# A change to a kernel

A Trainium2 kernel in raw Bass. Each change is traced through the code before it is run; then its result is given, and at the end why.

## The inputs

From the reference program:

~~~python
D_MODEL = 1024
BATCH = 1
SEQ = 512
DEPTH = 2
DEC_BATCH = 8
DEC_SEQ = 4
PAST_LEN = 4096
PAGE_SIZE = 128
MIX_WIDTH = D_MODEL
H_GLA = 4
DV_GLA = (MIX_WIDTH // 2) // H_GLA
DK_GLA = DV_GLA // 2
GATE_RANK = 16
GATE_TEMP = 16.0
H_RET = 4
DK_RET = (MIX_WIDTH // 2) // H_RET
DV_RET = DK_RET
D_FF = ((8 * D_MODEL // 3 + 127) // 128) * 128
CHUNK = 64
ROPE_BASE = 10000.0
EPS = 1e-6
PROJ_SIZES = (H_GLA * DK_GLA, H_GLA * DK_GLA, H_GLA * DV_GLA, H_GLA * DV_GLA, GATE_RANK,
              H_RET * DK_RET, H_RET * DK_RET, H_RET * DV_RET, H_RET * DV_RET)
PROJ_COLS = sum(PROJ_SIZES)
kernel_name = "hymba_gla_retnet_macaron_step"
_drawn_inputs = setup_inputs
def setup_inputs(seed: int = 0) -> dict:
    key = jax.random.key(seed)
    ks = jax.random.split(key, 16)
    f = jnp.float32
    nrm = lambda k, shape, s: jax.random.normal(k, shape, f) * s
    return {
        "x_prompt": nrm(ks[0], (BATCH, SEQ, D_MODEL), 1.0),
        "x_sample": nrm(ks[1], (DEC_BATCH, DEC_SEQ, D_MODEL), 1.0),
        "state_gla": nrm(ks[2], (DEPTH, DEC_BATCH, H_GLA, DK_GLA, DV_GLA), 2.0),
        "state_ret": nrm(ks[3], (DEPTH, DEC_BATCH, H_RET, DK_RET, DV_RET), 2.0),
        "norm_g": 1.0 + nrm(ks[4], (DEPTH, 6, D_MODEL), 0.05),
        "w1_gu": nrm(ks[5], (DEPTH, D_MODEL, 2 * D_FF), D_MODEL ** -0.5),
        "w1_down": nrm(ks[6], (DEPTH, D_FF, D_MODEL), D_FF ** -0.5),
        "w2_gu": nrm(ks[7], (DEPTH, D_MODEL, 2 * D_FF), D_MODEL ** -0.5),
        "w2_down": nrm(ks[8], (DEPTH, D_FF, D_MODEL), D_FF ** -0.5),
        "w_in": nrm(ks[9], (DEPTH, D_MODEL, PROJ_COLS), D_MODEL ** -0.5),
        "w_a2": nrm(ks[10], (DEPTH, GATE_RANK, H_GLA * DK_GLA), GATE_RANK ** -0.5),
        "b_a": nrm(ks[11], (DEPTH, H_GLA * DK_GLA), 0.1),
        "gn_gla": 1.0 + nrm(ks[12], (DEPTH, H_GLA * DV_GLA), 0.05),
        "gn_ret": 1.0 + nrm(ks[13], (DEPTH, H_RET * DV_RET), 0.05),
        "w_out": nrm(ks[14], (DEPTH, MIX_WIDTH, D_MODEL), MIX_WIDTH ** -0.5),
    }
def setup_inputs(seed=0):
    import zlib
    import numpy as np
    out = dict(_drawn_inputs(seed))
    spreads = {}
    factors = {}
    for name, (base, spread) in spreads.items():
        noise = np.random.default_rng([zlib.crc32(name.encode()), seed]).standard_normal(out[name].shape)
        drawn = base * np.exp(spread * noise) if base else spread * noise
        out[name] = __import__('jax').numpy.asarray(drawn.astype(out[name].dtype))
    for name, factor in factors.items():
        out[name] = (out[name] * factor).astype(out[name].dtype)
    return out
~~~

## The kernel

This version passes the check below. Parts that the changes do not touch are left out, as marked.

~~~python
from contextlib import ExitStack
import concourse.bass as bass
from concourse import mybir
F32 = mybir.dt.float32
F32R = mybir.dt.float32r
U8 = mybir.dt.uint8
ALU = mybir.AluOpType
ACT = mybir.ActivationFunctionType
AX = mybir.AxisListType
P = 128
EPS = 1e-6
LN_EXP = "natural_log_exp_and_others"
GATE_TEMP = 16.0
SPLIT_SLOTS = 4
UNITS = 4
UNIT_KT = 8
CH = 128
# ... lines 18 to 31 left out
def trunk_kernel(nc, x_prompt, x_sample, state_gla, state_ret, norm_g, w1_gu, w1_down, w2_gu, w2_down,
# ... lines 33 to 36 left out
    TP, D = x_prompt.shape[1:]
# ... lines 38 to 48 left out
    NCH = TP // CH
# ... lines 50 to 65 left out
    RET_K = RET_Q + HR * DKR
    RET_V = RET_K + HR * DKR
    RET_G = RET_V + HR * DV
    IN_GROUPS = (("qk_a", 0), ("q_r", RET_Q), ("k_r", RET_K), ("v_a", GLA_V), ("v_r", RET_V),
                 ("g_a", GLA_G), ("g_r", RET_G))
    NIN = 1 + UNITS * len(IN_GROUPS)
    UP_GROUPS, DOWN_GROUPS, OUT_GROUPS = KF // 2, KD, KD // UNITS
    UP = (0, UP_GROUPS + DOWN_GROUPS + len(IN_GROUPS) + OUT_GROUPS)
    DOWN = (UP[0] + UP_GROUPS, UP[1] + UP_GROUPS)
    WIN = DOWN[0] + DOWN_GROUPS
    WOUT = WIN + len(IN_GROUPS)
    GROUPS = DOWN[1] + DOWN_GROUPS
    NL = len(LEVELS)
    SCAN_SLOT = 5
    STEPS = ["q", "k"] + list(range(NL))
    STEP_SLOTS = [6, 8, 10, 12, 14, 15, 16, 17, 18, 19]
    DIFF_SLOT = dict(zip(STEP_SLOTS, STEPS))
    PROD_SLOT = dict(zip(STEP_SLOTS[1:], STEPS))
    SCORE_SLOT = {t + 1: s for t, s in PROD_SLOT.items() if s not in ("q", "k")}
    SCORE_SLOT.update({21: NL, 22: NL + 1})
    TAKE_SLOT = {t + 1: n for t, n in SCORE_SLOT.items()}
    DIAG_SLOT = STEP_SLOTS[-1] + 1
    ROT0 = 1 + UNITS
    V_LAST = 5 * UNITS
    G0 = V_LAST + 1
    S = NCH
    QUADS = P // TS
    KR, KG = HR * P, QT * P
    IN_ORDER = (1, 2, 3, 0) + tuple(range(4, NIN))
    IN_BANK = [6, 0, 2, 4] + [2 * (t % 2) for t in range(4, NIN)]
# ... lines 96 to 102 stand in the diff
    BACK_BANKS = ((2, 3), (5, 7), (1, 3), (5, 7), (1, 3))
    BACK_S_AT = 6
    DELTAS_BEHIND = {1: (0, 1), 2: (2, 3), 3: (4,), 4: (5, 6), 5: (7,)}
    UPDATE_ORDER = tuple(range(HG, HA)) + tuple(range(HG))
    with ExitStack() as ctx:
        def sb(name, shape, dt=F32):
            return ctx.enter_context(nc.sbuf_tensor(name, shape, dt))
        def sem(name):
            return ctx.enter_context(nc.semaphore(name))
        def sig(name, per_layer):
            return Signal(sem(name), per_layer)
        def overlay(*tensors):
            out = []
            with ExitStack() as place:
                for name, shape, dt in tensors:
                    out.append(place.enter_context(nc.sbuf_tensor(name, shape, dt)))
            return out
        x = sb("x", [P, KD, T])
        raw = sb("raw", [P, UNITS, UNIT_KT, P])
        w_hi = sb("w_hi", [P, SPLIT_SLOTS, UNIT_KT // 2, P], F32R)
        w_lo = sb("w_lo", [P, SPLIT_SLOTS, UNIT_KT // 2, P], F32R)
        cst = sb("cst", [P, consts.shape[1]])
        msk = sb("msk", [P, masks.shape[1]], U8)
        rstd_pre = sb("rstd_pre", [P, T])
        acc = sb("acc", [P, T])
        sq = sb("sq", [P, 2, T])
        tmp = sb("tmp", [P, 2, T])
        vecs = sb("vecs", [P, NV])
        chunk_decay = sb("chunk_decay", [P, QT, NCH + NS])
        s_gla = sb("s_gla", [P, 2, 2, QT, DV])
# ... lines 133 to 137 left out
        ret_state, gla_state, v_gla_s, v_split, k_split = overlay(
            ("ret_state", [P, HR, NS, DV], F32), ("gla_state", [P, QT, NS, DV], F32),
            ("v_gla_s", [TS, HG, P], F32), ("v_split", [P, HA, P], F32R),
            ("k_split", [P, HR * P + QT * P], F32R))
# ... lines 142 to 146 left out
        x_tok, vec_rows, mask_rows = overlay(("x_tok", [P, NCH + 1, D], F32), ("vec_rows", [P, P], F32),
                                             ("mask_rows", [P, masks.shape[1]], F32))
        y_tok, = overlay(("y_tok", [P, NCH + 1, D], F32))
        (qk_a, b_cum, e_buf, k_lvl, _, q_dec, k_dec, v_t, g_t, q_r, k_r, a_gla, a_gla_s, a_ret_s,
         w_a2_sb) = overlay(
# ... lines 152 to 158 left out
            ("a_gla", [P, 2, NCH, 2, CH], F32),
# ... lines 160 to 203 left out
        tables_loaded, masks_loaded, x_loaded = sem("tables_loaded"), sem("masks_loaded"), [sem(f"x_loaded{i}") for i in range(NCH)]
# ... lines 205 to 209 left out
        split_ready = [sem(f"split_ready{i}") for i in range(SPLIT_SLOTS)]
        split_used = [sem(f"split_used{i}") for i in range(SPLIT_SLOTS)]
# ... lines 212 to 237 left out
        NSTEP = NCH + 1
        turned, v_tok_ready, k_tok_ready = sig("turned", NSTEP + 1), sig("v_tok_ready", NCH), sig("k_tok_ready", NCH)
        qd_ready, q_zeroed, q_masked = sig("qd_ready", NCH - 1), sig("q_zeroed", 1), sig("q_masked", 1)
        ret_scores, a_ret_ready = sig("ret_scores", NSTEP), sig("a_ret_ready", NSTEP)
        state_delta, state_ready = sig("state_delta", NCH), sig("state_ready", NCH)
# ... lines 243 to 248 left out
        v_high, v_low = sig("v_high", 2), sig("v_low", 2)
        v_masked, s_delta, s_updated = sig("v_masked", HA), sig("s_delta", HA), sig("s_updated", HA)
# ... lines 251 to 260 left out
        def wait(eng, signal, l, i):
            eng.wait_ge(signal.sem, signal.at(l, i))
# ... lines 263 to 301 left out
        def _(sp):
            sp.dma_start(cst[:, 0:cc["cos"][0]], consts[:, 0:cc["cos"][0]]).then_inc(loaded, 16)
            for c_ in range(NCH // 2):
                sp.dma_start(x_tok[:, c_, :], x_prompt[0, c_ * P:(c_ + 1) * P, :]).then_inc(x_loaded[c_], 16)
            def unit(g, u, rows, kt):
                sp.wait_ge(split_ready[split_slot(u, 1)], 2 * g + (u // 2 + 1))
                sp.sem_inc(units_issued, 1)
# ... lines 309 to 318 left out
                with sp.Fori(0, DOWN_GROUPS) as m:
                    k_parts(l * GROUPS + DOWN[f] + m, w_down, l, bass.ds(m * P, P), DOWN_KT)
            with sp.Fori(0, DEPTH) as l:
                ffn(l, 0, w1_gu, w1_down)
                for j, (_, col) in enumerate(IN_GROUPS):
                    for u in range(UNITS):
                        unit(l * GROUPS + (WIN + j), u, w_in[l, :, col + u * P:col + (u + 1) * P], KD)
                for j in range(OUT_GROUPS):
                    for u in range(UNITS):
                        unit(l * GROUPS + (WOUT + j), u, w_out[l, :, j * (UNITS * P) + u * P:j * (UNITS * P) + (u + 1) * P], KD)
                    if j == 0:
                        sp.wait_ge(in_read.sem, l * NIN + NIN)
                        for h in range(HR):
                            sp.dma_start(ret_state[:, h, :, :], state_ret[l, :, h].rearrange("b k v -> k b v"))\
                                .then_inc(states_loaded, 16)
                        for q in range(QT):
                            sp.dma_start(gla_state[:, q, :, :], state_gla[l, :, 2 * q:2 * q + 2]
                                         .rearrange("b p k v -> (p k) b v")).then_inc(states_loaded, 16)
                ffn(l, 1, w2_gu, w2_down)
            y_rows = y_prompt[0].rearrange("(c p) d -> p c d", p=P)
            sp.wait_ge(y_copied, 4)
            sp.dma_start(y_rows[:, 0:2, :], y_tok[:, 0:2, :]).then_inc(stored, 16)
            sp.wait_ge(y_copied, 6)
            sp.dma_start(y_rows[:, 2:4, 0:W], y_tok[:, 2:4, 0:W]).then_inc(stored, 16)
            sp.wait_ge(y_copied_dve, 2)
            sp.dma_start(y_rows[:, 2:4, W:2 * W], y_tok[:, 2:4, W:2 * W]).then_inc(stored, 16)
            sp.wait_ge(y_copied, 7)
            sp.wait_ge(y_copied_dve, 3)
            sp.dma_start(y_sample.rearrange("b t d -> (b t) d"), y_tok[0:TS, NCH, :]).then_inc(stored, 16)
            sp.wait_ge(stored, 4 * 16)
# ... lines 349 to 359 stand in the diff
                    hi, lo = weight_place(u, half, k0, n, u in keep, own.get(u))
                    pool.wait_ge(hi_split, g * (2 * UNITS) + (i + 1))
                    pool.tensor_tensor(lo, raw[:, u, k0:k0 + n, :], hi.bitcast(F32), ALU.subtract)\
                        .then_inc(split_ready[split_slot(u, half)], 1)
            def spread_sample(l):
                wait(pool, in_read, l, NIN - 1)
                for n, src, dst in ((HA, v_t, v_spread), (HR, k_r, k_spread[:, 0:HR, :]), (QT, k_dec, k_spread[:, HR:HR + QT, :])):
                    o = pool.tensor_copy(dst.rearrange("p h (o t) -> p h o t", o=QUADS),
                                         src[:, :, TP:T].rearrange("p h (o t) -> p h o t", o=1).broadcast_to([P, n, QUADS, TS]))
                o.then_inc(rows_spread.sem, 1)
            def mask_queries(l):
                pool.wait_ge(tables_loaded, 16)
                wait(pool, o_ready, l, NCH - 2)
                pool.sem_inc(mask_begun, 1)
                pool.memset(acc[:, :], 0.0)
                pool.memset(v_tok[:, 0], 0.0).then_inc(q_zeroed.sem, 1)
                wait(pool, q_zeroed, l, 0)
                q_decay = c("q_decay").rearrange("p (h b t) -> p h b t", h=HR, b=1)[:, :, :, 0:DS]
                for n, src, dst in ((QT, q_dec, q_gla_s), (HR, q_r, q_ret_s)):
                    for b0, nb in ((0, NS - 1), (NS - 1, 1)):
                        t0, at, step_ = TP + b0 * DS, b0 * (TS + DS), (TS + DS if nb > 1 else DS)
                        scale = q_decay if n == HR else ones[:, 0:n * DS].rearrange("p (h b t) -> p h b t", h=n, b=1)
                        o = pool.tensor_tensor(
                            dst[:, :, at:at + nb * step_].rearrange("p h (b t) -> p h b t", b=nb)[:, :, :, 0:DS],
                            src[:, :, t0:t0 + nb * DS].rearrange("p h (b t) -> p h b t", b=nb),
                            scale.broadcast_to([P, n, nb, DS]), ALU.mult)
                o.then_inc(q_masked.sem, 1)
            for l in range(DEPTH):
                for f in range(2):
                    group(l * GROUPS + UP[f], FULL_KT, UNIT_ORDER if l or f else PAIR_ORDER, own=THIRD_OWN)
# ... lines 390 to 406 left out
        def _(pe):
            for s in range(SPLIT_SLOTS):
                pe.sem_inc(split_used[s], 1)
            def wait_split(g, u, half):
                pe.wait_ge(split_ready[split_slot(u, half)], 2 * g + (u // 2 + 3))
# ... lines 412 to 445 left out
            def turn_others():
                pe.wait_ge(sample_loaded, 16)
                pe.wait_ge(vec_ready, 1)
                for d in range(KD):
                    mm = pe.transpose(ps[:, 1, d * TS:(d + 1) * TS], x_tok[0:TS, NCH, d * P:(d + 1) * P], ident[0:TS, 0:TS])
                mm.then_inc(x_turned, 1)
                for c_ in range(NCH // 2, NCH):
                    pe.wait_ge(x_loaded[c_], 16)
# ... lines 454 to 482 left out
            def ffn(l, f):
# ... lines 484 to 486 left out
                elif l == 0:
                    keep_clock_up(WARM_UP, 2)
# ... lines 489 to 567 left out
            def level_scores(l, n):
# ... lines 569 to 574 left out
                for c_ in range(NCH):
# ... lines 576 to 582 left out
                if m < DS:
                    wait(pe, scores_taken, l, n - 1)
                    pe.sem_inc(sample_begun, 1)
# ... lines 586 to 591 left out
            def diagonal_scores(l, sample):
                wait(pe, diag_prod, l, 0)
                wait(pe, scores_taken, l, NL if sample else NL - 1)
                pe.sem_inc(sample_begun, 1)
# ... lines 596 to 601 left out
            def turn(l, c_):
# ... lines 603 to 607 left out
                elif c_ == 1:
                    wait(pe, o_normed, l, 0)
                elif c_ == 2:
# ... lines 611 to 622 left out
            def turn_sample(l, part):
                b0 = BANK0[S]
                if part == 0:
                    wait(pe, rows_spread, l, 0)
                    wait(pe, o_normed, l, NCH - 2)
                else:
                    wait(pe, o_gated, l, NCH - 3)
                for h in range(HG):
                    pe.transpose(ps[:, b0 + part, h * P:(h + 1) * P], v_spread[:, part * HG + h, :], ident)
                for i in range(QT if part else HR):
                    mm = pe.transpose(ps[:, b0 + 2 + part, i * P:(i + 1) * P], k_spread[:, part * HR + i, :], ident)
                mm.then_inc(turned.sem, 1)
            def scores(l, c_):
                t0, n, b0 = c_ * CH, (TS if c_ == S else CH), BANK0[c_]
                if c_ == S:
                    b0 = BANK0[NCH - 1] + 1
                    wait(pe, state_ready, l, NCH - 1)
# ... lines 640 to 646 left out
                if c_ == S:
# ... lines 648 to 679 left out
            def back(l, c_):
                n = TS if c_ == S else CH
# ... lines 682 to 685 left out
                elif c_ < S:
                    wait(pe, state_ready, l, c_)
                    if c_ == NCH - 1:
                        wait(pe, a_ret_ready, l, S)
# ... lines 690 to 696 left out
            def out_sample(l, heads):
                if heads[0] == 0:
                    wait(pe, q_masked, l, 0)
                    pe.wait_ge(states_loaded, l * STATE_LOADS + STATE_LOADS)
                    pe.sem_inc(sample_begun, 1)
                    wait(pe, v_low, l, 0)
                    wait(pe, k_decayed, l, 0)
                if heads[0] == HG:
                    wait(pe, v_low, l, 1)
                    wait(pe, a_ret_ready, l, S)
                def place(h):
                    a, i = out_slot(h)
                    return ps[0:TS, BANK0[S] + 2 * a, i * DV:(i + 1) * DV]
                for h in heads:
                    pe.matmul(place(h), a_gla_s[:, h % 2, h // 2, :] if h < HG else a_ret_s[:, h - HG, :],
                              v_gla_s[:, h, :] if h < HG else v_ret_s[:, h - HG, :], start=True, stop=False)
                for b in range(NS):
                    for h in heads:
                        if h < HG:
                            rows = slice(h % 2 * DKG, (h % 2 + 1) * DKG)
                            queries, state = q_gla_s[rows, h // 2, b * TS:(b + 1) * TS], gla_state[rows, h // 2, b, :]
                        else:
                            queries, state = q_ret_s[:, h - HG, b * TS:(b + 1) * TS], ret_state[:, h - HG, b, :]
                        mm = pe.matmul(place(h), queries, state, start=False, stop=(b == NS - 1))
                if heads[-1] == HA - 1:
                    mm.then_inc(o_ready.sem, 1)
            def sample_delta(l, i):
                h = UPDATE_ORDER[i]
                wait(pe, v_masked, l, i)
                if i == 0:
                    wait(pe, k_low, l, 0)
                if i >= 2:
                    wait(pe, s_updated, l, i - 2)
                else:
                    wait(pe, o_gated, l, S - 1)
                tile = HR + h // 2 if h < HG else h - HG
                keys = k_split[:, tile * P:(tile + 1) * P]
                for a in range(2):
                    mm = pe.matmul(ps[:, 2 * (i % 2) + a, :], keys,
                                   v_by_batch(i)[:, a * NS // 2:(a + 1) * NS // 2, :], start=True, stop=True)
                mm.then_inc(s_delta.sem, 1)
            def step(l, kind, c_):
                if kind == "turn":
                    turn(l, c_)
                elif kind == "scores":
                    scores(l, c_)
                else:
                    out(l, c_)
            def mixing_tail(l):
                back(l, 1)
                turn(l, 2)
                turn(l, 3)
                scores(l, 2)
                out(l, 2)
                scores(l, 3)
                out(l, 3, range(0, 2))
# ... lines 753 to 763 stand in the diff
                g = l * GROUPS + WOUT
                for half, k0, n in half_units(KD):
                    for j in range(2):
                        wait_split(g, j, half)
                    for k in range(n):
                        if k0 + k == BACK_S_AT:
                            back(l, S)
                        wait(pe, ol_ready, l, k0 + k)
                        for j in range(2):
                            s = split_slot(j, half)
                            products(w_hi[:, s, k, :], w_lo[:, s, k, :], o_hi, o_lo, k0 + k, 4 + 2 * j, k0 + k == 0,
                                     k0 + k == KD - 1, parts=(0,))
                for j in range(2):
                    for half, k0, n in half_units(KD):
                        s = split_slot(j, half)
                        for k in range(n):
                            wait(pe, ol_ready, l, 2 * HA + k0 + k)
                            mm = products(w_hi[:, s, k, :], w_lo[:, s, k, :], o_hi, o_lo, k0 + k, 4 + 2 * j, k0 + k == 0,
                                          k0 + k == KD - 1, parts=(1,))
                        mm.then_inc(split_used[s], 1)
            def out_projection(l):
                first_out_pair(l)
                for m in range(1, KD - 2):
                    if m > 1:
                        wait(pe, y_read, l, Y_AT[1] + m - 2)
                        unit(l * GROUPS + (WOUT + m // UNITS), m % UNITS, KD, o_hi, o_lo, 0, 4 + 2 * (m % 2), True, True)
                    for i in DELTAS_BEHIND[m]:
                        sample_delta(l, i)
                last_out_tiles(l)
            def last_out_tiles(l):
                g = l * GROUPS + (WOUT + OUT_GROUPS - 1)
                def slots_free(u):
                    for half in range(2):
                        pe.sem_inc(split_used[split_slot(u, half)], 1)
# ... lines 798 to 823 left out
            for c_ in range(NCH // 2):
                pe.wait_ge(x_loaded[c_], 16)
# ... lines 826 to 871 left out
        def _(act):
            def pre_high(l, q, a, k):
                wait_x(act, l, q, a, k)
                act.activation(xs_hi[:, k, TOK[a]], x[:, k, TOK[a]], ACT.Copy, scale=gain(l, 2 * q, k))\
                    .then_inc(xh_ready.sem, 1)
            def pre_square(l, q, j):
                act.activation(x_sq[:, 2 * j:2 * j + 2, :], x[:, 2 * j:2 * j + 2, :], ACT.Square).then_inc(xsq_ready.sem, 1)
            def root(dst, src, i, log_sig, ready_sig, l):
                act.activation(dst, src, ACT.Ln, bias=eps, scale=1.0 / D).then_inc(log_sig.sem, 1)
                wait(act, log_sig, l, i)
                act.activation(dst, dst, ACT.Exp, scale=-0.5).then_inc(ready_sig.sem, 1)
            def post_root(l, q, a):
                wait(act, post_sum, l, 2 * q + a)
                root(acc[:, TOK[a]], bank_part(4, a), 2 * q + a, post_log, post_ready, l)
            def split_high(g, u, kts, halves_of=(0, 1), keep=False, own=None):
                for half in halves_of:
                    if half == 0:
                        act.wait_ge(raw_ready[u], g * 16 + 16)
                    _, k0, n = half_units(kts[u])[half]
                    if not keep and own is None:
                        act.wait_ge(split_used[split_slot(u, half)], 2 * g + (u // 2 + 1))
                    hi, _ = weight_place(u, half, k0, n, keep, own)
                    act.activation(hi, raw[:, u, k0:k0 + n, :], ACT.Copy).then_inc(hi_split, 1)
            def split_in(l, t):
                if t < NIN:
                    split_high(l * GROUPS + (WIN + (t - 1) // UNITS), (t - 1) % UNITS, FULL_KT)
                else:
                    split_high(l * GROUPS + WOUT, t - NIN, FULL_KT)
            def first_group(l, q):
                return l * GROUPS + (UP[0], WIN, UP[1])[q]
# ... lines 902 to 911 stand in the diff
                if (l, q) in STATS_BEHIND:
                    post_root(*STATS_BEHIND[l, q], 1)
                if q != 2:
                    split_high(g, 2, FULL_KT, own=w_third)
                for k in range(KD):
                    pre_high(l, q, 1, k)
                    if k % 4 == 3:
                        pre_square(l, q, k // 2 - 1)
                        pre_square(l, q, k // 2)
                split_high(g, 3, FULL_KT)
                if q != 1:
                    split_high(g + 1, 0, FULL_KT)
                if q == 0:
                    act.dma_start(a_raw[:, :, :], w_in[l, :, A_LO:A_LO + GR].rearrange("(k p) m -> p k m", p=P))\
                        .then_inc(a_loaded, 16)
                elif q == 1:
                    for i in range(2):
                        act.dma_start(w_a2_sb[i * GR:(i + 1) * GR, :], w_a2[l]).then_inc(w_a2_loaded, 16)
                wait(act, pre_sum, l, q)
                for cols, place in STATS_PLACE:
                    o = act.activation(rstd_pre[:, cols], place, ACT.Ln, bias=eps, scale=1.0 / D)
                o.then_inc(pre_log.sem, 1)
                wait(act, pre_log, l, q)
                act.activation(rstd_pre[:, :], rstd_pre[:, :], ACT.Exp, scale=-0.5).then_inc(pre_ready.sem, 1)
            def up_pair(l, f, i, next_kts, units=((0, 1), (2, 3))):
                for par in range(2):
                    at = l * gate_scaled.per + i * 2 + (f * KF + par + 1)
                    act.wait_ge(gate_scaled.sem, at)
                    act.activation(tmp[:, 0, :], tmp[:, 0, :], ACT.Silu).then_inc(gate_silu.sem, 1)
                    act.wait_ge(h_prod.sem, at)
# ... lines 942 to 956 left out
            def split_before(l, q, g0, m):
# ... lines 958 to 960 left out
                elif m + 2 == KD - 1:
                    split_high(g0 + (m + 2) // UNITS, (m + 2) % UNITS, FULL_KT, (0,), own=w_fourth)
            def split_behind(l, q, g0, m):
# ... lines 964 to 967 left out
                elif m + 2 < KD - 1:
                    split_high(g0 + (m + 2) // UNITS, (m + 2) % UNITS, FULL_KT, own=w_third if m + 2 == KD - 2 else None)
                elif m + 2 < KD:
# ... lines 971 to 978 left out
            def post_norm(l, q, g0, last_unit, after_tile=None):
# ... lines 980 to 991 left out
                if q == 1:
# ... lines 993 to 1003 left out
                    for k in range(AHEAD_OF_6):
                        pre_high(l, 2, 0, k)
# ... lines 1006 to 1015 left out
                if not last:
                    for k in range(KD // 2):
                        pre_high(l + q // 2, (q + 1) % 3, 0, k)
# ... lines 1019 to 1032 left out
            def act_step(l, kind, c_):
                n, b0 = TS if c_ == S else CH, BANK0[c_]
                if kind == "turn":
                    wait(act, turned, l, c_)
                    if c_:
                        wait(act, state_delta, l, c_ - 1)
                    if c_ >= 2:
                        wait(act, o_ready, l, c_ - 2)
                    for i in range(2):
                        act.activation(v_tok[:, c_ % 2, 4 * i:4 * i + 4, :],
                                       ps[:, b0 + i, :].rearrange("p (h v) -> p h v", v=DV), ACT.Copy)
                    act.activation(k_tok[:, KR:KR + KG], ps[:, b0 + 3, 0:KG], ACT.Copy).then_inc(v_tok_ready.sem, 1)
                elif kind == "squares":
                    wait(act, o_ready, l, c_)
                    for a in range(2):
                        o = act.activation(sq[0:n, a, 0:4 * DV], ps[0:n, b0 + 2 * a, :], ACT.Square)
                    o.then_inc(o_sq.sem, 1)
                elif kind == "root":
                    if c_ < 2:
                        act.preload_act_table_set(LN_EXP)
                    wait(act, o_ms, l, c_)
                    act.activation(rms[0:n, 1, :], rms[0:n, 0, :], ACT.Ln, bias=eps[0:n], scale=1.0 / DV)\
                        .then_inc(o_log.sem, 1)
                    wait(act, o_log, l, c_)
                    act.activation(rms[0:n, 0, :], rms[0:n, 1, :], ACT.Exp, scale=-0.5).then_inc(o_root.sem, 1)
                    if c_ < 2:
                        act.preload_act_table(ACT.Silu)
# ... lines 1060 to 1065 left out
            def take_sample(l, part):
                wait(act, turned, l, S + part)
                bank = ps[:, BANK0[S] + part, :].rearrange("p (h v) -> p h v", v=DV)
                act.activation((v_gla_s, v_ret_s)[part][:, :, :], bank[0:TS], ACT.Copy)
                act.activation(v_split[:, HG * part:HG * part + HG, :], bank, ACT.Copy).then_inc(v_high.sem, 1)
            def take_sample_keys(l):
                act.activation(k_split[:, KR:KR + KG], ps[:, BANK0[S] + 3, 0:KG], ACT.Copy)
                wait(act, k_decayed, l, 0)
                act.activation(k_split[:, 0:KR], tmp[:, 0, 0:KR], ACT.Copy).then_inc(k_high.sem, 1)
            def store_prompt_states(l):
                last = NCH - 1
# ... lines 1077 to 1082 left out
            def high_outputs(l, part):
                if part == 0:
                    wait(act, first_gated, l, 0)
                wait(act, o_gated, l, (0, NCH - 2, S - 1)[part])
# ... lines 1087 to 1092 left out
            def store_sample_state(l, i):
# ... lines 1094 to 1098 left out
                elif h % 2:
# ... lines 1100 to 1108 left out
            act.dma_start(x_tok[0:TS, NCH, :], x_sample.rearrange("b t d -> (b t) d")).then_inc(sample_loaded, 16)
# ... lines 1110 to 1116 left out
            for c_ in range(NCH // 2, NCH):
                act.wait_ge(x_loaded[c_ - NCH // 2], 16)
                act.dma_start(x_tok[:, c_, :], x_prompt[0, c_ * P:(c_ + 1) * P, :]).then_inc(x_loaded[c_], 16)
            for l in range(DEPTH):
# ... lines 1121 to 1135 left out
                for t in range(SCAN_SLOT, NIN):
                    if t == NIN - 1:
                        act_step(l, "squares", 1)
                        act_step(l, "root", 1)
                        copy_first(l)
                    split_in(l, t + 2)
                    if ROT0 <= t < ROT0 + 2 * HR:
                        swap_halves(l, t)
                    if t in DIFF_SLOT:
                        s = DIFF_SLOT[t]
                        if s == "q":
                            wait(act, b_ready, l, 0)
                            act.activation(e_buf[:, :, :], b_cum[:, :, :], ACT.Exp, scale=1.0 / GATE_TEMP)\
                                .then_inc(exp_ready.sem, 1)
                        else:
                            n = 0 if s == "k" else 1 + s
                            wait(act, diff_ready, l, n)
                            act.activation(e_buf[:, :, :], e_buf[:, :, :], ACT.Exp, scale=1.0 / GATE_TEMP)\
                                .then_inc(exp_ready.sem, 1)
                    if t == G0 - 1:
                        act.preload_act_table(ACT.Silu)
                    if t >= G0:
                        wait(act, in_read, l, t)
                        act.activation(g_t[:, t - G0, :], g_t[:, t - G0, :], ACT.Silu).then_inc(silu_done.sem, 1)
                    if t in IN_SLOT_STEPS:
                        kind, c_ = IN_SLOT_STEPS[t]
                        for part in HALF_STEPS.get(kind, (kind,)):
                            act_step(l, part, c_)
                act_step(l, "turn", 2)
                act.preload_act_table_set(LN_EXP)
                act_step(l, "turn", 3)
                act_step(l, "squares", 2)
# ... lines 1168 to 1175 stand in the diff
                high_outputs(l, 1)
                act_step(l, "squares", S)
                act_step(l, "root", S)
                high_outputs(l, 2)
                post_norm(l, 1, l * GROUPS + WOUT, out_unit, after_tile=store_behind)
                pre_norm(l, 2, AHEAD_OF_6)
                up(l, 1)
                post_norm(l, 2, l * GROUPS + DOWN[1], down_unit)
            for n, (chunks, half) in enumerate(((range(0, 2), 0), (range(0, 2), 1), (range(2, 4), 0))):
                act.wait_ge(y_turned, n + 1)
                for c_ in chunks:
                    act.activation(y_tok[:, c_, half * W:(half + 1) * W], ps[:, 2 * c_ + half, :], ACT.Copy)\
                        .then_inc(y_copied, 1)
            act.wait_ge(y_turned, 5)
            act.activation(y_tok[0:TS, NCH, 0:W], ps[0:TS, 0, :], ACT.Copy).then_inc(y_copied, 1)
            act.wait_ge(states_stored, DEPTH * STATE_DMAS)
        @block.vector
        def _(dve):
            def pre_low(l, q, a, k):
                wait(dve, xh_ready, l, (2 * q + a) * KD + k)
                dve.scalar_tensor_tensor(out=xs_lo[:, k, TOK[a]], in0=x[:, k, TOK[a]], scalar=gain(l, 2 * q, k),
                                         in1=xs_hi[:, k, TOK[a]].bitcast(F32), op0=ALU.mult, op1=ALU.subtract)\
                   .then_inc(xs_ready.sem, 1)
            def add_x_squares(l, q):
                for n, (to, frm, size, ready, step) in enumerate(((0, 2, 2, 1, None), (4, 6, 2, 3, None), (0, 4, 2, None, 1),
                                                                  (0, 1, 1, None, 2))):
                    if ready is not None:
                        wait(dve, xsq_ready, l, q * KP + ready)
                    if step is not None:
                        wait(dve, xsq_step, l, q * KP + step)
# ... lines 1206 to 1304 left out
            def products(l, s):
# ... lines 1306 to 1308 left out
                if s == "q":
                    dve.tensor_copy(chunk_decay[:, :, 0:NCH], e_buf[:, :, CH - 1:TP:CH])
                    dve.tensor_copy(chunk_decay[:, :, NCH:NCH + NS], e_buf[:, :, TP + DS - 1:T:DS])
                    dve.tensor_tensor(q_dec[:, :, :], queries, e_buf[:, :, :], ALU.mult).then_inc(prod_ready.sem, 1)
                elif s == "k":
# ... lines 1314 to 1325 left out
            def take_scores(l, n):
# ... lines 1327 to 1330 left out
                for p in range(2):
                    if n < NL:
# ... lines 1333 to 1335 left out
                        o = dve.copy_predicated(
                            a_gla[:, p].rearrange("p c x (n h m) -> p (c x) n h m", h=2, m=m)[:, :, :, 1, :],
                            mask.rearrange("p (x n m) -> p x n m", x=1, m=m).broadcast_to([P, 2 * NCH, nb, m]),
                            ps[:, 4 + 2 * (n % 2) + p, :].rearrange("p (x n m) -> p x n m", x=2 * NCH, m=m))
# ... lines 1340 to 1347 left out
                    elif n == NL:
                        mask = msk[:, NL * (CH // 2):NL * (CH // 2) + CH].rearrange("p (x t) -> p x t", x=1)
                        for hh in range(QT):
                            o = dve.copy_predicated(a_gla[:, p, :, hh, :], mask.broadcast_to([P, NCH, CH]),
# ... lines 1352 to 1357 left out
            def turn_keys(l, c_):
                wait(dve, turned, l, c_)
                if 0 < c_ < S:
                    wait(dve, state_delta, l, c_ - 1)
                kt, decay = (tmp[:, 0, 0:KR], c("k_decay_s")) if c_ == S else (k_tok[:, 0:KR], c("k_decay"))
# ... lines 1363 to 1365 left out
                o.then_inc((k_decayed if c_ == S else k_tok_ready).sem, 1)
            def low_values(l, part):
                wait(dve, v_high, l, part)
                low, heads = slice(P // 2, P), slice(HG * part, HG * part + HG)
                dve.tensor_tensor(v_split[low, heads, :], ps[low, BANK0[S] + part, :].rearrange("p (h v) -> p h v", v=DV),
                                  v_split[low, heads, :].bitcast(F32), ALU.subtract).then_inc(v_low.sem, 1)
            def low_keys(l):
                wait(dve, k_high, l, 0)
                for at in (TS, 3 * TS):
                    low = slice(at, at + TS)
                    dve.tensor_tensor(k_split[low, 0:KR], tmp[low, 0, 0:KR], k_split[low, 0:KR].bitcast(F32), ALU.subtract)
                    o = dve.tensor_tensor(k_split[low, KR:KR + KG], ps[low, BANK0[S] + 3, 0:KG],
                                          k_split[low, KR:KR + KG].bitcast(F32), ALU.subtract)
                o.then_inc(k_low.sem, 1)
            def decay_scores(l, c_):
                t0 = c_ * CH
                wait(dve, ret_scores, l, c_)
                if c_ == S:
                    dve.tensor_tensor(a_ret_s.rearrange("p h t -> p (h t)"), ps[0:TS, BANK0[NCH - 1] + 1, 0:HR * TS],
# ... lines 1385 to 1390 left out
                if 0 < c_ < S:
# ... lines 1392 to 1419 left out
            def sum_squares(l, c_):
                n = TS if c_ == S else CH
# ... lines 1422 to 1426 left out
            def norm_outputs(l, c_):
                n = TS if c_ == S else CH
                wait(dve, o_root, l, c_)
                if c_:
                    wait(dve, o_turned, l, c_ - 1)
                for a in range(2):
                    o = dve.tensor_tensor(o_tok[0:n, 4 * a:4 * a + 4, :],
                                          ps[0:n, BANK0[c_] + 2 * a, :].rearrange("p (h v) -> p h v", v=DV),
                                          rms[0:n, 0, 4 * a:4 * a + 4].rearrange("p (h v) -> p h v", v=1)
                                          .broadcast_to([n, 4, DV]), ALU.mult)
                o.then_inc(o_normed.sem, 1)
            def gate_outputs(l, c_):
                t0, n = c_ * CH, TS if c_ == S else CH
                wait(dve, silu_done, l, HA - 1)
                if c_ == 0:
                    wait(dve, first_copied, l, 0)
                    for a in range(2):
                        v = v_t[:, 4 * a:4 * a + 4, 0:CH]
                        o = dve.tensor_tensor(v, v, g_t[:, 4 * a:4 * a + 4, 0:CH], ALU.mult)
                    o.then_inc(first_gated.sem, 1)
                    return
                wait(dve, o_turned, l, c_)
                for a in range(2):
                    o = dve.tensor_tensor(v_t[:, 4 * a:4 * a + 4, t0:t0 + n],
                                          ps[:, BACK_BANKS[c_][a], 0:4 * n].rearrange("p (h t) -> p h t", t=n),
                                          g_t[:, 4 * a:4 * a + 4, t0:t0 + n], ALU.mult)
                o.then_inc(o_gated.sem, 1)
            def low_outputs(l, part):
                for h in range(HA):
                    wait(dve, oh_ready, l, part * HA + h)
                    dve.scalar_tensor_tensor(out=o_lo[:, h, CONV[part]], in0=v_t[:, h, CONV[part]], scalar=head_gain(l, h),
                                             in1=o_hi[:, h, CONV[part]].bitcast(F32), op0=ALU.mult, op1=ALU.subtract)\
                       .then_inc(ol_ready.sem, 1)
            def mask_values(l, i):
# ... lines 1461 to 1466 stand in the diff
            def update_sample_state(l, i):
                h = UPDATE_ORDER[i]
                wait(dve, s_delta, l, i)
                delta = ps[:, 2 * (i % 2):2 * (i % 2) + 2, :]
                if h < HG:
                    rows, q = slice(h % 2 * DKG, (h % 2 + 1) * DKG), h // 2
                    for b in range(NS):
                        o = dve.scalar_tensor_tensor(out=gla_state[rows, q, b, :], in0=gla_state[rows, q, b, :],
                                                     scalar=chunk_decay[rows, q, NCH + b:NCH + b + 1],
                                                     in1=delta[rows, b // 4, b % 4 * DV:(b % 4 + 1) * DV],
                                                     op0=ALU.mult, op1=ALU.add)
                else:
                    s = ret_state[:, h - HG, :, :].rearrange("p (a b) v -> p a (b v)", a=2)
                    o = dve.scalar_tensor_tensor(out=s, in0=s, scalar=gammas[h - HG] ** DS, in1=delta, op0=ALU.mult,
                                                 op1=ALU.add)
                o.then_inc(s_updated.sem, 1)
            def dve_step(l, kind, c_):
                if kind == "turn":
                    turn_keys(l, c_)
                elif kind == "scores":
                    decay_scores(l, c_)
                elif kind == "state":
                    update_states(l, c_)
                elif kind == "squares":
                    sum_squares(l, c_)
                elif kind == "root":
                    norm_outputs(l, c_)
                else:
                    gate_outputs(l, c_)
            dve.wait_ge(loaded, LOADS)
# ... lines 1497 to 1524 left out
            for l in range(DEPTH):
# ... lines 1526 to 1529 left out
                for t in IN_ORDER:
# ... lines 1531 to 1535 left out
                    if t == NIN - 2:
                        dve_step(l, "scores", 1)
                        dve_step(l, "state", 1)
                    if t == NIN - 1:
                        dve_step(l, "squares", 1)
                        dve_step(l, "root", 1)
# ... lines 1542 to 1550 left out
                    if t == SCAN_SLOT:
                        wait(dve, z_ln, l, 0)
                        wait(dve, z_min, l, 0)
                        dve.tensor_tensor(k_lvl[:, :, :], k_lvl[:, :, :], e_buf[:, :, :], ALU.subtract)\
                           .then_inc(log_gate.sem, 1)
                        wait(dve, log_gate, l, 0)
                        for q in range(QT):
                            o = dve.tensor_tensor_scan(b_cum[:, q, :], c("scan_keep"), k_lvl[:, q, :], 0.0, ALU.mult, ALU.add)
                        o.then_inc(b_ready.sem, 1)
                    if ROT0 < t <= ROT0 + 2 * HR:
                        rotate(l, t - 1 - ROT0)
                    if t in PROD_SLOT:
                        products(l, PROD_SLOT[t])
                    if t in DIFF_SLOT:
                        exponents(l, DIFF_SLOT[t])
                    if t == DIAG_SLOT:
                        wait(dve, prod_ready, l, NL + 1)
                        dve.tensor_tensor(e_buf[:, :, :], qk_a[:, 0:QT, :], qk_a[:, QT:2 * QT, :], ALU.mult)\
                           .then_inc(diag_prod.sem, 1)
                    if t in IN_SLOT_STEPS:
                        kind, c_ = IN_SLOT_STEPS[t]
                        for part in HALF_STEPS.get(kind, (kind,)):
                            dve_step(l, part, c_)
                dve_step(l, "back", 1)
                dve_step(l, "turn", 2)
                dve_step(l, "scores", 2)
                dve_step(l, "state", 2)
                dve_step(l, "turn", 3)
                dve_step(l, "back", 0)
                dve_step(l, "scores", 3)
                dve_step(l, "squares", 2)
# ... lines 1582 to 1593 stand in the diff
                mask_values(l, 0)
                low_outputs(l, 1)
                dve_step(l, "squares", S)
                dve_step(l, "root", S)
                dve_step(l, "back", S)
                low_outputs(l, 2)
                mask_values(l, 1)
                for i in range(2):
                    update_sample_state(l, i)
                    mask_values(l, i + 2)
                for m in range(KD):
                    add_squares(l, 1, m)
                    for i in DELTAS_BEHIND.get(m, ()) if m > 1 else ():
                        update_sample_state(l, i)
                        if i + 2 < HA:
                            mask_values(l, i + 2)
                residual(l, 1, pre=(l, 2))
                up(l, 1)
                for m in range(KD):
                    add_squares(l, 2, m)
                residual(l, 2, pre=(l + 1, 0) if l + 1 < DEPTH else None)
            dve.wait_ge(y_turned, 4)
            for c_ in range(NCH // 2, NCH):
                dve.tensor_copy(y_tok[:, c_, W:2 * W], ps[:, 2 * c_ + 1, :]).then_inc(y_copied_dve, 1)
            dve.wait_ge(y_turned, 5)
            dve.tensor_copy(y_tok[0:TS, NCH, W:2 * W], ps[0:TS, 2, :]).then_inc(y_copied_dve, 1)
_INS = ["x_prompt", "x_sample", "state_gla", "state_ret", "norm_g", "w1_gu", "w1_down", "w2_gu", "w2_down",
        "w_in", "w_a2", "b_a", "gn_gla", "gn_ret", "w_out"]
PAST_LEN = 4096
ROPE_BASE = 10000.0
# ... lines 1624 to 1661 left out
    return tab, np.concatenate(parts, 1).astype(np.float32), [float(g) for g in gam]
def kernel(**inputs):
# ... lines 1664 to 1672 left out
    B, TP, D = given["x_prompt"].shape
# ... lines 1674 to 1685 left out
~~~

## The check

Each version is built for the chip and then run in the instruction-level simulator with its race detector on. The run must end, and the outputs must be finite and agree with the reference within bounds. A version can fail by a data race, a semaphore race, a deadlock, NaN or inf, wrong values, a read of memory that it has not written, or a refusal by the build. The simulator fills memory that was never written with NaN and refuses most reads of bytes that still belong to an earlier tile. The race detector takes semaphore waits and drains, with what follows from them, as order. Queue order serves between TensorE's matmuls and transposes, except in the row-tile case below; on another engine it does not order a compute instruction's write after an earlier compute instruction's read, whatever the distance. It also counts as data races, when nothing orders them, two engines on one PSUM bank and 32-partition quadrant, reads included; two matmuls from different row tiles of one tiling mode into one bank and quadrant; and two Pool instructions in which different Q7 cores both read or both write the same 16 partitions, the cores being counted from each operand's start partition. A wait on an engine's compute instruction covers its earlier compute instructions. Most reads of SBUF or PSUM bytes last written under another tensor's name are refused, padding included.

## Change 1, to the kernel above

~~~diff
--- before.py
+++ after.py
@@ -96,7 +96,7 @@
     IN_SLOT_STEPS = {23: ("turn", 0), 24: ("scores", 0), 25: ("out", 0), 26: ("turn", 1)}
     HALF_STEPS = {"out": ("squares", "root"), "scores": ("scores", "state")}
     TURN_BANKS = ((4, 5, 6, 7), (5, 6, 7, 3))
-    WARM_UP, AHEAD_OF_6 = 4, 4
+    WARM_UP, AHEAD_OF_6 = 7, 4
     STATS_AT, SUMS_AT = (2, 2, 4), 3
     assert NCH == 4
     BANK0 = (4, 4, 0, 4, 0)
@@ -349,11 +349,8 @@
         @block.gpsimd
         def _(pool):
             for s in range(SPLIT_SLOTS):
-                pool.sem_inc(split_ready[s], 1)
+                pool.sem_inc(split_ready[s], 2)
             pool.wait_ge(loaded, LOADS)
-            pool.wait_ge(x_loaded[NCH // 2 - 1], 16)
-            for s in range(SPLIT_SLOTS):
-                pool.sem_inc(split_ready[s], 1)
             def group(g, kts, order=UNIT_ORDER, keep=(), own={}):
                 for i, (u, half) in enumerate(order):
                     _, k0, n = half_units(kts[u])[half]
@@ -753,11 +750,11 @@
                 turn_sample(l, 0)
                 back(l, 2)
                 out(l, 3, range(2, HR))
-                turn_sample(l, 1)
                 scores(l, S)
                 out_sample(l, (0, 1))
+                turn_sample(l, 1)
+                out_sample(l, (2, 3))
                 back(l, 3)
-                out_sample(l, (2, 3))
                 for h in range(HG, HA):
                     out_sample(l, (h,))
             def first_out_pair(l):
@@ -902,10 +899,10 @@
             def pre_norm(l, q, first=0):
                 g = first_group(l, q)
                 for k in range(first, KD):
-                    if l == 0 and q == 0 and k % 4 == 0:
+                    pre_high(l, q, 0, k)
+                    if l == 0 and q == 0 and k % 4 == 3:
                         for u in range(2):
                             split_high(g, u, FULL_KT, (k // 4,))
-                    pre_high(l, q, 0, k)
                 if l == 0 and q == 0:
                     act.dma_start(cst[:, cc["cos"][0]:], consts[:, cc["cos"][0]:]).then_inc(tables_loaded, 16)
                     act.dma_start(mask_rows[:, :], masks).then_inc(masks_loaded, 16)
@@ -1168,8 +1165,8 @@
                 act_step(l, "root", 2)
                 take_sample(l, 0)
                 act_step(l, "squares", 3)
+                act_step(l, "root", 3)
                 take_sample(l, 1)
-                act_step(l, "root", 3)
                 take_sample_keys(l)
                 store_prompt_states(l)
                 high_outputs(l, 0)
@@ -1461,6 +1458,8 @@
                 h = UPDATE_ORDER[i]
                 if i >= 2:
                     wait(dve, s_delta, l, i - 2)
+                elif i == 0:
+                    wait(dve, v_low, l, 1)
                 dve.tensor_tensor(v_by_batch(i), v_split[:, h:h + 1, :].bitcast(F32).broadcast_to([P, NS, DV]),
                                   c("batch_mask").rearrange("p (b x) -> p b x", x=1).broadcast_to([P, NS, DV]),
                                   ALU.mult).then_inc(v_masked.sem, 1)
@@ -1582,12 +1581,12 @@
                 dve_step(l, "root", 2)
                 dve_step(l, "state", 3)
                 low_values(l, 0)
+                dve_step(l, "turn", S)
                 dve_step(l, "back", 2)
-                dve_step(l, "turn", S)
                 dve_step(l, "squares", 3)
                 dve_step(l, "scores", S)
+                dve_step(l, "root", 3)
                 low_values(l, 1)
-                dve_step(l, "root", 3)
                 low_keys(l)
                 dve_step(l, "back", 3)
                 low_outputs(l, 0)
~~~

### Trace

1. The diff, in order.
 - `WARM_UP` goes from 4 to 7; it feeds `keep_clock_up(WARM_UP, 2)` on PE.
 - Pool gives `split_ready[s]` 2 at once; the wait on `x_loaded[1]` and the second increment go.
 - PE tail: `turn_sample(l, 1)` moves behind `scores(l, S)` and `out_sample (0, 1)`; `out_sample (2, 3)` goes before `back(l, 3)`.
 - ACT `pre_norm`: `pre_high` precedes the first splits, now at k = 3 and 7.
 - ACT: root 3 precedes `take_sample(l, 1)`.
 - DVE `mask_values`: new wait on `v_low` 1 for i = 0.
 - DVE: turn S precedes back 2; root 3 precedes `low_values(l, 1)`.

2. `split_ready`. SP waits for `2 * g + (u // 2 + 1)`: at g = 0 units 0, 1 need 1 and units 2, 3 need 2. All pass at once, into four different `raw[:, u]`, which nothing has used. At g = 1, u = 0 SP needs 3, so unit 0's Pool subtraction (2 to 3) must come first. PE needs 3 for g = 0, u = 0, again that subtraction. At g = 1, u = 2 SP needs 4, unit 2's. All printed increments are Pool's. The printed Pool group reads `raw` and the high half behind `hi_split`, not `x_tok`, so the lost wait guarded timing only.

3. Early ACT. Do the half indices survive? k = 3 gives `k // 4` = 0 and k = 7 gives 1, the same halves in the same u order, so the `hi_split` count still matches the Pool's pair order. `pre_high` needs turned x; the visible x turns wait on loads, not on splits. The later ACT DMAs remain behind. No cycle is visible.

4. `WARM_UP`. The body of `keep_clock_up` is left out. Whether 7 is only a repeat count cannot be read; its arguments look like a count and a bank.

5. PE tail banks, with `BANK0[S]` = 0. `turn_sample` 0 writes banks 0 and 2, part 1 writes 1 and 3; `back` 2 uses 1 and 3, `back` 3 uses 5 and 7; `scores` S uses 5; chunk 3's output sits in 4 and 6; sample outputs go to 0 and 2. Does `out_sample (0, 1)` overwrite unread turns? It waits on `v_low` 0, which follows `v_high` 0 (bank 0 read by both engines), and on `k_decayed` (bank 2 read). Part 1 then waits on `o_gated` 1, the second increment after chunk 1's, hence chunk 2's: banks 1 and 3 are free. `back` 3 waits on `a_ret_ready` S, so bank 5 has been read.

6. Did `scores` S lean on part 1's `o_gated` wait? Its bank is 5, not 1 or 3, and it still waits on `state_ready` 3; chunk 1's gating of bank 5 is earlier on DVE than state 3. Closed.

7. Written bits: the two heads of a pair hold open groups together, with two calls as before. Part 1's transposes touch other banks, so no group is cleared by the move. The Trainium skill's PSUM page limits a clear to one bank and the written quadrants.

8. Deadlock walk. DVE: low 0 (needs `turned` S, ACT take 0), turn S, back 2 (PE `back` 2), squares 3 (ACT squares 3, PE out 3), scores S (PE `scores` S, needing state 3, already done), root 3 (ACT root 3, needing squares 3), low 1 (ACT take 1, PE part 1), keys, back 3. PE part 1 needs low 0, turn S and back 2, all earlier. PE `back` 3 needs root 3, which needs nothing later. `out_sample (2, 3)` asks no new wait. The order is acyclic.

9. Turn S writes `tmp[:, 0]` before back 2. It still waits `turned` S, and PE gave that after `o_normed` 2, covering DVE through root 2. The old extra, `o_turned` 2, adds visibly only `state_ready` 2, earlier still.

10. `mask_values` 0 reads `v_split` head 4, written in its low half by `low_values` 1. Formerly `o_normed` 3 came after that write and returned through `back` 3. Now it comes before, and `k_high` does not include it. The DVE page of the Trainium skill says queue position does not make a same-engine read after write safe; the added `v_low` 1 wait orders it. i = 1 (head 5) follows the same wait.

11. `v_ret_s` is read from head 4 on, behind `v_low` 1. `rms`: squares S overwrites it after `o_sq` S, which follows `o_ready` S, PE `back` 3 and `o_normed` 3. `o_tok` at root 3 keeps `o_turned` 2. Bank 3: ACT's key copy follows part 1, and DVE `low_keys` follows `k_high`. Closed.

12. No fault stands. The riskiest access is the `v_split` read in `mask_values` 0, closed by `wait(dve, v_low, l, 1)`; the remaining doubt is in the unprinted `keep_clock_up` and overlays. The forecast is a pass.

Verdict before the run: it passes the check (chance of passing: 84 in 100).

### Result

The version passed the check. It also gave the right result on a Trainium2 chip.

## Why change 1 passed

A near version failed with a data race:

~~~text
RaceCondition: Single-core race (core 0)
READ(v_split) without proper synchronization with prior op WRITE(v_split) which is DVE instruction #351, but this READ is only synchronized with DVE instructions through #350.
Prior Instruction I-14676 : DVE TensorTensor wait:S[v_high]>=2 out=[dt.float32r@v_split_set+66048:[[1024, 64], [1, 512]]] in=[dt.float32@ps_set+262656:[[4096, 64], [1, 512]], dt.float32@v_split_set+66048:[[1024, 64], [1, 512]]] op=AluOpType.subtract  update:S[v_low]++1
[cut]
~~~

From that version to this one:

~~~diff
--- before.py
+++ after.py
@@ -1459,4 +1459,6 @@
                 if i >= 2:
                     wait(dve, s_delta, l, i - 2)
+                elif i == 0:
+                    wait(dve, v_low, l, 1)
                 dve.tensor_tensor(v_by_batch(i), v_split[:, h:h + 1, :].bitcast(F32).broadcast_to([P, NS, DV]),
                                   c("batch_mask").rearrange("p (b x) -> p b x", x=1).broadcast_to([P, NS, DV]),
~~~

The easiest place to break is the read of `v_split` in `mask_values(l, 0)`. Its head is 4, whose low-order part `low_values(l, 1)` writes on partitions 64 to 127 of the same tensor.

Before the change, DVE issued `low_values(l, 1)` before root 3. The `o_normed` increment of root 3 therefore covered that write, and the order came back to DVE through PE's `back(l, 3)` and the `o_turned` wait in `gate_outputs`. The change puts root 3 first, so that chain now ends before the write. The `k_high` wait in `low_keys` does not cover it either, since ACT's key copies wait on `k_decayed`, not on `v_low`.

The near version lacks only the `v_low` wait. Its message names the writer: a DVE subtract with `S[v_high]>=2`, updating `v_low`, with a `v_split` output on 64 partitions. The reader is ordered only "through #350", and the write is #351. The message does not name the reader; it is likely `mask_values(l, 0)`, because the wait added there clears the fault.

The rule comes from the message and the check: queue order on DVE does not order this read. The Trainium skill's VectorE page likewise says the drain does not make a same-engine read after write safe. `wait(dve, v_low, l, 1)` supplies the order, and `mask_values(l, 1)` issues after it.

The trace in hindsight. The forecast was right. Step 10 decided it: it found the lost path through `o_normed` 3 and `back` 3, excluded `k_high`, and closed the read with the added wait. The near version's message confirms that account.



Step 4 rested on the left-out body of `keep_clock_up`. Steps 3, 7, 9 and 11 rested partly on left-out lines: the x turns, `out_slot`, `back`, and the waits in `sum_squares`. The pass settles for the check the doubts of step 12, `keep_clock_up` with 7 and the overlays, and the separate chip run gave the right result.

To carry over. When a same-engine step that signals another engine is moved ahead of a write, check whether a later read of that write was ordered only by that signal's return, and look for a direct wait on the write's own semaphore.
